# A change to a kernel

A Trainium2 kernel in Tile. Each change is traced through the code before it is run; then its result is given, and at the end why.

## The inputs

From the reference program:

~~~python
D_MODEL = 1024
BATCH = 1
SEQ = 1024
DEPTH = 1
A_HEADS = 16
A_KV_HEADS = 2
A_HEAD_DIM = 64
A_GROUP = A_HEADS // A_KV_HEADS
A_WIDTH = A_HEADS * A_HEAD_DIM
A_KV_WIDTH = A_KV_HEADS * A_HEAD_DIM
WINDOW = 128
BLOCK = 128
ROPE_THETA = 10000.0
B_HEADS = 4
B_QK_WIDTH = D_MODEL // 2
B_V_WIDTH = D_MODEL
B_KEY_DIM = B_QK_WIDTH // B_HEADS
B_VAL_DIM = B_V_WIDTH // B_HEADS
GATE_RANK = 16
GATE_TAU = 16.0
CHUNK = 64
EPS = 1e-5
NEG_INF = -1e30
IN_SPLITS = (A_WIDTH, A_KV_WIDTH, A_KV_WIDTH, A_WIDTH,
             B_QK_WIDTH, B_QK_WIDTH, B_V_WIDTH, B_V_WIDTH,
             GATE_RANK,
             D_MODEL, D_MODEL)
IN_WIDTH = (2 * A_WIDTH + 2 * A_KV_WIDTH + 2 * B_QK_WIDTH + 2 * B_V_WIDTH
            + GATE_RANK + 2 * D_MODEL)
kernel_name = 'hybrid_swa_sink_gla_gated_block'
_drawn_inputs = setup_inputs
def setup_inputs(seed: int = 0) -> dict:
    key = jax.random.key(seed)
    ks = jax.random.split(key, 13)
    f32 = jnp.float32
    def lin(k, shape, fan_in):
        return jax.random.normal(k, shape, f32) * (fan_in ** -0.5)
    x = jax.random.normal(ks[0], (BATCH, SEQ, D_MODEL), f32)
    positions = jnp.broadcast_to(jnp.arange(SEQ, dtype=jnp.int32)[None, :], (BATCH, SEQ))
    norm_w = 1.0 + 0.02 * jax.random.normal(ks[1], (DEPTH, D_MODEL), f32)
    w_in = lin(ks[2], (DEPTH, D_MODEL, IN_WIDTH), D_MODEL)
    a_sinks = 0.5 * jax.random.normal(ks[3], (DEPTH, A_HEADS), f32)
    b_gate_up = lin(ks[4], (DEPTH, GATE_RANK, B_QK_WIDTH), GATE_RANK)
    b_gate_bias = 0.1 * jax.random.normal(ks[5], (DEPTH, B_QK_WIDTH), f32)
    b_out_norm_w = 1.0 + 0.02 * jax.random.normal(ks[6], (DEPTH, B_VAL_DIM), f32)
    w_a_proj = lin(ks[7], (DEPTH, A_WIDTH, D_MODEL), A_WIDTH)
    w_b_proj = lin(ks[8], (DEPTH, B_V_WIDTH, D_MODEL), B_V_WIDTH)
    w_out = lin(ks[9], (DEPTH, D_MODEL, D_MODEL), D_MODEL)
    final_norm_w = 1.0 + 0.02 * jax.random.normal(ks[10], (D_MODEL,), f32)
    return {'x': x, 'positions': positions, 'norm_w': norm_w, 'w_in': w_in,
            'a_sinks': a_sinks, 'b_gate_up': b_gate_up, 'b_gate_bias': b_gate_bias,
            'b_out_norm_w': b_out_norm_w, 'w_a_proj': w_a_proj, 'w_b_proj': w_b_proj,
            'w_out': w_out, 'final_norm_w': final_norm_w}
def setup_inputs(seed=0):
    import zlib
    import numpy as np
    out = dict(_drawn_inputs(seed))
    spreads = {}
    factors = {'norm_w': 4.05,
     'a_sinks': 64.0,
     'b_gate_bias': 4.073,
     'b_out_norm_w': 24.323,
     'final_norm_w': 8.497}
    for name, (base, spread) in spreads.items():
        noise = np.random.default_rng([zlib.crc32(name.encode()), seed]).standard_normal(out[name].shape)
        drawn = base * np.exp(spread * noise) if base else spread * noise
        out[name] = __import__('jax').numpy.asarray(drawn.astype(out[name].dtype))
    for name, factor in factors.items():
        out[name] = (out[name] * factor).astype(out[name].dtype)
    return out
~~~

## The kernel

This version passes the check below. Parts that the changes do not touch are left out, as marked.

~~~python
from contextlib import ExitStack, contextmanager, nullcontext
import numpy as np
import concourse.bass as bass
import concourse.tile as tile
from concourse import mybir
from concourse._compat import with_exitstack
F32 = mybir.dt.float32
F32R = mybir.dt.float32r
I32 = mybir.dt.int32
AF = mybir.ActivationFunctionType
ALU = mybir.AluOpType
PSUM = bass.MemoryType.PSUM
DRAM = bass.MemoryType.DRAM
P = 128
T = 1024
D = 1024
NT = T // P
KT = D // P
TH = T // 512
EPS = 1e-5
NEG = -1e30
AH, AKV, AD = 16, 2, 64
BH, BK, BV = 4, 128, 256
RANK = 16
O_AQ, O_AK, O_AV, O_AG = 0, 1024, 1152, 1280
O_BQ, O_BK, O_BV, O_BG = 2304, 2816, 3328, 4352
O_LOW, O_MA, O_MB = 5376, 5392, 6416
C_ID, C_FREQ, C_LE, C_UP = 0, 128, 129, 257
C_KEEP, C_COLS = 257, 385
MAGIC = 12582912.0
def _constants():
    c = np.zeros((P, C_COLS), np.float32)
    r = np.arange(P)
    c[:, C_ID : C_ID + P] = np.eye(P)
    c[:, C_LE : C_LE + P] = r[:, None] <= r[None, :]
    c[:, C_UP : C_UP + P] = r[:, None] < r[None, :]
    freq = (10000.0 ** (-np.arange(32) / 32.0)).astype(np.float32)
    c[:, C_FREQ] = freq[r % 32]
    return c
def _turn_parts(k):
    from fractions import Fraction
    pi = Fraction(314159265358979323846264338327950288419716939937510582097494459, 10**62)
    f = Fraction(2**k) / (2 * pi)
    f -= round(f)
    hi = Fraction(round(f * 4096), 4096)
    return float(hi), float(f - hi)
@with_exitstack
def layer_kernel(ctx: ExitStack, tc: tile.TileContext, consts, x, positions, norm_w, w_in, a_sinks,
                 b_gate_up, b_gate_bias, b_out_norm_w, w_a_proj, w_b_proj, w_out, final_norm_w, out):
    nc = tc.nc
    def pool_of(**kw):
        return tc.tile_pool(reuse_waits="tile", **kw)
    w_in, x, out = w_in[0], x[0], out[0]
    w_a_proj, w_b_proj, w_out = w_a_proj[0], w_b_proj[0], w_out[0]
    const = ctx.enter_context(pool_of(name="const", bufs=1))
    wraw = ctx.enter_context(pool_of(name="wraw", bufs=2))
    wpart = ctx.enter_context(pool_of(name="wpart", bufs=3))
    spill = ctx.enter_context(pool_of(name="spill", bufs=1, space=DRAM))
    pj = ctx.enter_context(pool_of(name="pj", bufs=2, space=PSUM))
    psum = {}
    @contextmanager
    def banks(**bufs):
        with ExitStack() as c:
            for tag, n in bufs.items():
                psum[tag] = c.enter_context(pool_of(name=f"ps_{tag}", bufs=n, space=PSUM))
            yield
    def bank(tag):
        return psum[tag].tile([P, 512], F32, tag=tag, name=tag)
    psum["pj"] = pj
    sp_cum = spill.tile([BH * BK, T], F32, name="sp_cum")
    sp_oa = spill.tile([D, T], F32, name="sp_oa")
    sp_ob = spill.tile([D, T], F32, name="sp_ob")
    sp_ma = spill.tile([D, T], F32, name="sp_ma")
    sp_mb = spill.tile([D, T], F32, name="sp_mb")
    sp_bq = spill.tile([BH * BK, T], F32, name="sp_bq")
    sp_bk = spill.tile([BH * BK, T], F32, name="sp_bk")
    sp_bv = spill.tile([T, BH * BV], F32, name="sp_bv")
    sp_bg = spill.tile([BH * BV, T], F32, name="sp_bg")
    sp_t1 = spill.tile([D, T], F32, name="sp_t1")
    sp_rope = spill.tile([3, 32, T], F32, name="sp_rope")
    rest = [nc.gpsimd]
    def split_w(raw, h, l):
        nc.scalar.copy(h, raw)
        rest[0].tensor_sub(l, raw, h.bitcast(F32))
    def wtile(w, col):
        raw = wraw.tile([P, KT, P], F32, name="wr")
        nc.sync.dma_start(raw, w[:, col : col + P].rearrange("(k p) c -> p k c", p=P))
        h, l = (wpart.tile([P, KT * P], F32R, name=f"w{y}").rearrange("p (k c) -> p k c", k=KT) for y in "hl")
        split_w(raw, h, l)
        return [(h[:, 4 * i : 4 * i + 4, :], l[:, 4 * i : 4 * i + 4, :]) for i in range(2)]
    pace = []
    def half_product(p, w, m, start, stop):
        for k in range(4):
            with tc.issue_after(pace.pop(0)) if pace else nullcontext():
                for y, (a, b) in enumerate(((w[0], m[0]), (w[0], m[1]), (w[1], m[0]))):
                    nc.tensor.matmul(p, a[:, k, :], b[:, k, :], start=start and k == 0 and y == 0, skip_group_check=True,
                                     stop=stop and k == 3 and y == 2)
    def proj(w, m):
        p = bank("pj")
        for i in range(2):
            half_product(p, w[i], m[i], i == 0, i == 1)
        return p
    def rstd_of(pool, ss, n, width):
        r = pool.tile([P, width], F32, name="rstd")
        nc.gpsimd.tensor_scalar(r, ss, 1.0 / n, EPS, ALU.mult, ALU.add)
        nc.gpsimd.tensor_tensor(r, r, mhalf[:, :width], ALU.pow)
        return r
    big = ctx.enter_context(pool_of(name="big", bufs=1, side="right"))
    hctx = ExitStack()
    def slot(pool, tag, dt=F32R):
        return pool.tile([P, 4, 512], dt, tag=tag, name=tag)
    def halves():
        return [[[slot(big, f"o{4 * j + 2 * i + y}") for y in range(2)] for i in range(2)] for j in range(TH)]
    hT = halves()
    mwork = hctx.enter_context(pool_of(name="mwork", bufs=2, side="right"))
    cst = const.tile([P, C_KEEP], F32, name="cst")
    ident = cst[:, C_ID : C_ID + P]
    le = cst[:, C_LE : C_LE + P]
    mhalf = const.tile([P, 8], F32, name="mhalf")
    nc.gpsimd.memset(mhalf, -0.5)
    c1 = ExitStack()
    c1.enter_context(banks(sc=2, pt=2, av=2))
    with ExitStack() as cx:
        xp = cx.enter_context(pool_of(name="xp", bufs=3, side="right"))
        xp1 = cx.enter_context(pool_of(name="xp1", bufs=1, side="right"))
        nwb = xp1.tile([P, D], F32, name="nwb")
        xts = []
        for t in range(NT):
            xt = xp1.tile([P, D], F32, name=f"xt{t}")
            nc.sync.dma_start(xt, x[t * P : (t + 1) * P, :])
            xts.append(xt)
            if t == 0:
                nc.sync.dma_start(cst[:, :P], consts[:, :P])
                nc.sync.dma_start(nwb, norm_w.to_broadcast([P, D]))
            if t == 3:
                w_first = wtile(w_in, O_MA)
        for t in range(NT):
            xt = xts[t]
            junk = xp.tile([P, D], F32, name="junk", bufs=1)
            ss = xp.tile([P, 1], F32, name="ss")
            nc.scalar.activation(junk, xt, AF.Square, accum_out=ss)
            r = rstd_of(xp, ss, D, 1)
            nc.vector.scalar_tensor_tensor(xt, xt, r, nwb, ALU.mult, ALU.mult)
            for half in range(2):
                p = bank("sc" if half else "pt")
                for k in range(4):
                    kk = half * 4 + k
                    nc.tensor.transpose(p[:, k * P : (k + 1) * P], xt[:, kk * P : (kk + 1) * P], ident)
                pv = p.rearrange("p (k t) -> p k t", k=4)
                hs, ls = (y[:, :, t % 4 * P : t % 4 * P + P] for y in hT[t // 4][half])
                nc.scalar.copy(hs, pv)
                nc.vector.tensor_sub(ls, pv, hs.bitcast(F32))
    gctx = ExitStack()
    lp = gctx.enter_context(pool_of(name="lp", bufs=1, side="right"))
    rctx = ExitStack()
    rp = rctx.enter_context(pool_of(name="rp", bufs=1, side="right"))
    sctx = ExitStack()
    tp = sctx.enter_context(pool_of(name="tp", bufs=1))
    t1, t2, t3, t4 = ([tp.tile([P, 4, 512], F32R, name=f"t{i}{y}") for y in "hl"] for i in range(1, 5))
    b11, b21 = hT[0]
    b12, b22 = hT[1]
    def f(m, y, k):
        return m[y][:, k, :].bitcast(F32)
    def t_sums():
        with pool_of(name="tb", bufs=2) as tb:
            for k in range(4):
                def t_split(m, r):
                    nc.scalar.copy(m[0][:, k, :], r)
                    nc.gpsimd.tensor_sub(m[1][:, k, :], r, f(m, 0, k))
                def difference(m, a, b):
                    r = tb.tile([P, 512], F32, name="tr")
                    r2 = tb.tile([P, 512], F32, name="tr2")
                    nc.vector.tensor_sub(r, f(a, 0, k), f(b, 0, k))
                    nc.vector.tensor_sub(r2, f(a, 1, k), f(b, 1, k))
                    nc.vector.tensor_add(r, r, r2)
                    t_split(m, r)
                    return r
                def less(m, a, r):
                    nc.vector.tensor_sub(r, f(a, 0, k), r)
                    nc.vector.tensor_add(r, r, f(a, 1, k))
                    t_split(m, r)
                r = difference(t1, b12, b11)
                less(t2, b22, r)
                less(t4, b21, r)
                difference(t3, b22, b12)
    nc.sync.dma_start(cst[:, P:], consts[:, P:C_KEEP])
    upf = rp.tile([P, P], F32, name="upf")
    nc.sync.dma_start(upf, consts[:, C_UP:])
    sinks = const.tile([P, AH], F32, name="sinks")
    nc.sync.dma_start(sinks, a_sinks.to_broadcast([P, AH]))
    pos = rp.tile([P, 256], I32, name="pos")
    for g in range(4):
        nc.sync.dma_start(pos[g * 32 : g * 32 + 32, :], positions[:, g * 256 : g * 256 + 256].to_broadcast([32, 256]))
    lwr = rp.tile([P, KT, RANK], F32, name="lwr")
    nc.sync.dma_start(lwr, w_in[:, O_LOW : O_LOW + RANK].rearrange("(k p) c -> p k c", p=P))
    lw = rp.tile([P, KT, P], F32R, name="lw")
    nc.vector.memset(lw[:, :, 2 * RANK :].bitcast(F32), 0.0)
    nc.vector.tensor_copy(lw[:, :, :RANK], lwr)
    nc.vector.tensor_sub(lw[:, :, RANK : 2 * RANK], lwr, lw[:, :, :RANK].bitcast(F32))
    gur = rp.tile([P, BH * BK], F32, name="gur")
    for g in range(8):
        nc.sync.dma_start(gur[g * 16 : g * 16 + 16, :], b_gate_up[0])
    gu = lp.tile([P, BH * BK], F32R, name="gu")
    gut = rp.tile([P, BH * BK], F32R, name="gut")
# ... lines 205 to 207 left out
    gbias = lp.tile([P, BH], F32, name="gbias")
    nc.sync.dma_start(gbias, b_gate_bias[0].rearrange("(h e) -> e h", h=BH))
    bnw = lp.tile([P, 2], F32, name="bnw")
    nc.sync.dma_start(bnw, b_out_norm_w[0].rearrange("(v p) -> p v", p=P))
    nc.vector.tensor_scalar_mul(bnw, bnw, 0.25 * BK**-0.5)
    run = lp.tile([P, 512], F32, name="run")
    nc.gpsimd.memset(run, 1.0)
    nc.gpsimd.memset(run[:, ::P], 0.0)
    def m_tiles(cs, w=None):
        w = w or [wtile(w_in, O_MA + c * P) for c in cs]
        for th in range(TH):
            for c, wc in zip(cs, w):
                p = proj(wc, hT[th])
                m = mwork.tile([P, 512], F32, name="gt")
                nc.scalar.activation(m, p, AF.Tanh, scale=0.5)
                nc.sync.dma_start(sp_ma[c * P : (c + 1) * P, th * 512 : th * 512 + 512], m)
    fillers = list(range(8))
    def silu2(pool, name, w, th, bufs=None):
        p = proj(w, hT[th])
        t = mwork.tile([P, 512], F32, name="gt")
        nc.scalar.activation(t, p, AF.Tanh, scale=0.5)
        g = pool.tile([P, 512], F32, name=name, bufs=bufs)
        nc.vector.scalar_tensor_tensor(g, t, 1.0, p, ALU.add, ALU.mult)
        return g
    m_tiles([fillers.pop(0)], [w_first])
    low = lp.tile([P, T], F32R, name="low")
    for th in range(TH):
        sl = slice(th * 512, th * 512 + 512)
        p = bank("pj")
        for k in range(KT):
            for y in range(2):
                nc.tensor.matmul(p, lw[:, k, :], hT[th][k // 4][y][:, k % 4, :], start=k == 0 and y == 0,
                                 stop=k == KT - 1 and y == 1)
        for o in (0, 64):
            nc.scalar.copy(low[o : o + 32, sl], p[0:32, :])
            nc.vector.tensor_sub(low[o + 32 : o + 64, sl], p[0:32, :], low[0:32, sl].bitcast(F32))
    t_sums()
    ang = rp.tile([P, 256], F32, name="ang")
    nc.vector.tensor_copy(ang, pos)
    nc.vector.tensor_scalar_mul(ang, ang, cst[:, C_FREQ : C_FREQ + 1])
    digits = []
    for i, k in enumerate((22, 11, 0)):
        d = rp.tile([P, 256], F32, name=f"dig{i}")
        nc.vector.tensor_scalar(d, ang, 2.0**-k, MAGIC, ALU.mult, ALU.add)
        nc.vector.tensor_scalar(d, d, MAGIC, None, ALU.subtract)
        nc.vector.scalar_tensor_tensor(ang, d, -(2.0**k), ang, ALU.mult, ALU.add)
        digits.append((d, *_turn_parts(k)))
    turns = rp.tile([P, 256], F32, name="turns")
    rnd = rp.tile([P, 256], F32, name="rnd")
    def reduce_turns():
        nc.vector.tensor_scalar(rnd, turns, MAGIC, None, ALU.add)
        nc.vector.tensor_scalar(rnd, rnd, MAGIC, None, ALU.subtract)
        nc.vector.tensor_sub(turns, turns, rnd)
    nc.vector.tensor_scalar_mul(turns, digits[0][0], digits[0][1])
    for d, hi, lo in digits[1:]:
        nc.vector.scalar_tensor_tensor(turns, d, hi, turns, ALU.mult, ALU.add)
    reduce_turns()
    for d, hi, lo in digits:
        nc.vector.scalar_tensor_tensor(turns, d, lo, turns, ALU.mult, ALU.add)
    hi0, lo0 = _turn_parts(0)
    nc.vector.scalar_tensor_tensor(turns, ang, hi0 + lo0, turns, ALU.mult, ALU.add)
    trig = [rp.tile([P, 256], F32, name=f"trig{i}") for i in range(3)]
    two_pi = float(np.float32(2 * np.pi))
    pi_lo = float(np.nextafter(np.float32(np.pi), np.float32(0)))
    for i in range(2):
        if i == 1:
            nc.vector.tensor_scalar(turns, turns, 0.25, None, ALU.add)
        reduce_turns()
        a = rp.tile([P, 256], F32, name="rad")
        nc.vector.tensor_scalar(a, turns, two_pi, pi_lo, ALU.mult, ALU.min)
        nc.vector.tensor_scalar(a, a, -pi_lo, None, ALU.max)
        nc.scalar.activation(trig[i], a, AF.Sin)
    nc.vector.tensor_scalar_mul(trig[2], trig[0], -1.0)
    for i in range(3):
        for g in range(4):
            nc.sync.dma_start(sp_rope[i, :, g * 256 : g * 256 + 256], trig[i][g * 32 : g * 32 + 32, :])
    caus = const.tile([P, P], I32, name="caus")
    nc.vector.tensor_copy(caus, le)
    up = const.tile([P, 2, P], I32, name="up")
    for h in range(2):
        nc.vector.tensor_copy(up[:, h, :], upf)
    cend = const.tile([P, BH, 2 * NT], F32, name="cend")
    neg = const.tile([P, 1], F32, name="neg")
    nc.vector.memset(neg, NEG)
    for _ in range(3):
        m_tiles([fillers.pop(0)])
    rctx.close()
    c1.close()
    slots = []
    def part(raw, n):
        if n == 256:
            slots.clear()
            h, l = (wpart.tile([P, KT * P], F32R, name=f"w{y}") for y in "hl")
        else:
            if not slots:
                two = [wpart.tile([P, KT * P], F32R, name=f"w{y}") for y in "hl"]
                slots.extend([[y[:, i * 512 : i * 512 + 512] for y in two] for i in (1, 0)])
            h, l = slots.pop()
        h, l = (y.rearrange("p (k c) -> p k c", k=4) for y in (h, l))
        split_w(raw, h, l)
        return h, l
    def token_product(p, w, m, t, start, stop):
        for k in range(4):
            for y, (i, j) in enumerate(((0, 0), (1, 0), (0, 1))):
                nc.tensor.matmul(p, m[i][:, k, t * P : t * P + P], w[j][:, k, :], start=start and k == 0 and y == 0, skip_group_check=True,
                                 stop=stop and k == 3 and y == 2)
    def seven_products(raw, tset, n, u_pool, dest, emit, order, early=None, fine=False, after=None):
        (a11, a21), (a12, a22) = raw
        b11, b21, t4, t2, t3, t1, b22 = tset
        nb = n // P
        w = {i: part(r, n) for i, r in ((1, a11), (2, a12), (6, a22))}
        nc.vector.tensor_add(a22, a21, a22)
        nc.vector.tensor_sub(a21, a11, a21)
        nc.vector.tensor_sub(a11, a22, a11)
        nc.vector.tensor_sub(a12, a12, a11)
        by = {1: (b11, a11), 2: (b21, a12), 3: (t2, a11), 4: (t1, a22), 5: (t3, a21), 6: (t4, a22), 7: (b22, a12)}
        x, u = {}, {}
        def like(p, o):
            return p.rearrange("p (t c) -> p t c", t=2) if len(o.shape) == 3 else p
        def product(i, b):
            if n == P:
                half_product(x[i][b], w[i], by[i][0], i not in (3, 5, 7), i not in (1, 3, 4))
            else:
                for t in range(2):
                    token_product(x[i][b][:, t * 256 : t * 256 + 256], w[i], by[i][0], 2 * b + t,
                                  t == 0 and i not in (3, 5, 7), t == 1 and i not in (1, 3, 4))
        def give(a, th, i, j):
            for b in range(nb):
                o = dest(a, th, b)
                nc.vector.tensor_add(o, like(u[i][b], o), like(x[j][b], o))
                emit(o, a, th, b)
        for i in order:
            if i not in w:
                w[i] = part(by[i][1], n)
            x[i] = x[{3: 1, 5: 1, 7: 4}[i]] if i in (3, 5, 7) else [bank("sj") for b in range(nb)]
            if i == 7 and fine:
                break
            for b in range(nb):
                product(i, b)
            if i in (1, 3, 5):
                u[i] = [u_pool.tile([P, 512], F32, name=f"u{i}") for b in range(nb)]
                for b in range(nb):
                    nc.scalar.copy(u[i][b], x[i][b])
                    if i == 3 and early:
                        early(u[i][b], 0, 1, b)
            if i == 2:
                give(0, 0, 1, 2)
            if i in (4, 5) and 4 in x and 5 in u:
                give(1, 1, 5, 4)
            if i in (5, 6) and 6 in x and 5 in u:
                give(1, 0, 5, 6)
            if i == 7:
                give(0, 1, 3, 7)
            if after:
                after(i)
        if fine:
            for b in range(nb):
                o = dest(0, 1, b)
                for t in range(2):
                    c = slice(t * 256, t * 256 + 256)
                    token_product(x[7][b][:, c], w[7], b22, 2 * b + t, False, t == 1)
                    nc.vector.tensor_add(o[:, t, :], u[3][b][:, c], x[7][b][:, c])
                    emit(o, 0, 1, b, (t,))
    sctx.enter_context(banks(sj=6))
    sr = sctx.enter_context(pool_of(name="sr", bufs=4))
    up_ = sctx.enter_context(pool_of(name="up_", bufs=2))
    def log_gate(hd, th):
        p = bank("pj")
        sl = slice(th * 512, th * 512 + 512)
        nc.tensor.matmul(p, gu[:, hd * BK : hd * BK + BK], low[:, sl], start=True, stop=True)
        gx = up_.tile([P, 512], F32, name="u3")
        ge = up_.tile([P, 512], F32, name="u1")
        bias = gbias[:, hd : hd + 1]
        nc.scalar.activation(ge, p, AF.Abs, bias=bias)
        nc.vector.tensor_scalar(gx, p, bias, 0.0, ALU.add, ALU.min)
        nc.scalar.activation(ge, ge, AF.Exp, scale=-1.0)
        nc.scalar.activation(ge, ge, AF.Ln, bias=1.0)
        nc.vector.tensor_sub(gx, gx, ge)
        nc.vector.tensor_tensor_scan(ge, run, gx, 0.0, ALU.mult, ALU.add)
        ends = cend[:, hd, th * 8 : th * 8 + 8]
        nc.vector.tensor_copy(ends, ge[:, 63::64])
        nc.vector.tensor_sub(gx.rearrange("p (n t) -> p n t", n=4), ge.rearrange("p (n t) -> p n t", n=4),
                             ends[:, ::2].rearrange("p (n t) -> p n t", t=1).to_broadcast([P, 4, P]))
        nc.sync.dma_start(sp_cum[hd * BK : hd * BK + BK, sl], gx)
    def pair(col, n, emit):
        raw = []
        for i in range(2):
            rows = w_in[i * 512 : i * 512 + 512, :]
            if n == P:
                r = sr.tile([P, 4, 256], F32, name="sraw")
                nc.sync.dma_start(r, rows[:, col : col + 256].rearrange("(k p) c -> p k c", p=P))
                raw.append([r[:, :, :P], r[:, :, P:]])
            else:
                raw.append([sr.tile([P, 4, 256], F32, name="sraw") for a in range(2)])
                for a in range(2):
                    c = col + a * n
                    nc.sync.dma_start(raw[i][a], rows[:, c : c + n].rearrange("(k p) c -> p k c", p=P))
        seven_products(raw, (b11, b21, t4, t2, t3, t1, b22), n, up_,
                       lambda a, th, b: up_.tile([P, 512], F32, name="c"), emit,
                       range(1, 8) if n == P else (1, 2, 6, 3, 5, 4, 7))
    def keep(sp, row, mode=None):
        def emit(c, a, th, b):
            if mode == "tanh":
                nc.scalar.activation(c, c, AF.Tanh, scale=0.5)
            elif mode == "silu":
                t = mwork.tile([P, 512], F32, name="gt")
                nc.scalar.activation(t, c, AF.Tanh, scale=0.5)
                nc.vector.scalar_tensor_tensor(c, t, 1.0, c, ALU.add, ALU.mult)
                nc.gpsimd.tensor_scalar_mul(c, c, bnw[:, a : a + 1])
            elif mode in ("up", "down"):
                t = mwork.tile([P, 512], F32, name="gt")
                r = row + a * P
                nc.sync.dma_start(t, sp_cum[r : r + P, th * 512 : th * 512 + 512])
                nc.scalar.activation(t, t, AF.Exp, scale=1.0 / 16.0 if mode == "up" else -1.0 / 16.0)
                nc.gpsimd.tensor_mul(c, c, t)
            if mode == "token":
                t = th * 512 + b * 256
                nc.sync.dma_start(sp[t : t + 256, row + a * BV : row + a * BV + BV].rearrange("(t p) c -> p t c", p=P),
                                  c.rearrange("p (t c) -> p t c", t=2))
            else:
                nc.sync.dma_start(sp[row + a * P : row + a * P + P, th * 512 : th * 512 + 512], c)
        return emit
    for c in range(0, 8, 2):
        pair(O_MB + c * P, P, keep(sp_mb, c * P, "tanh"))
        for th in range(TH):
            log_gate(c // 2, th)
    for c in range(0, BH, 2):
# ... lines 435 to 442 left out
    with ExitStack() as c2:
        c2.enter_context(banks(sc=3, pt=1, av=2))
# ... lines 445 to 448 left out
        cos = ap0.tile([P, T], F32, name="cos")
        sin = ap0.tile([P, T], F32, name="sin")
# ... lines 451 to 453 left out
        def rope(w, th):
            sl = slice(th * 512, th * 512 + 512)
            p = proj(w, hT[th])
            q = ap0.tile([P, 512], F32, name="q", bufs=2)
            nc.scalar.copy(q, p)
            qs = ap0.tile([P, 512], F32, name="qs", bufs=2)
# ... lines 460 to 466 left out
        kk = [[(aps if g else ap0).tile([P, NT + 1, P], F32R, name=f"k{g}{x}") for x in "hl"] for g in range(AKV)]
# ... lines 468 to 471 left out
        for th in range(TH):
# ... lines 473 to 481 left out
        vv = ap1.tile([P, NT, AKV, 2 * AD], F32R, name="vv")
        dv = ap1.tile([P, NT, AKV, 2 * AD], F32R, name="dv")
        vctx = ExitStack()
        vpool = vctx.enter_context(pool_of(name="vpool", bufs=1, side="right"))
        vfs = vpool.tile([P, NT + 1, AKV, AD], F32, name="vfs")
        nc.gpsimd.memset(vfs[:, 0], 0.0)
        w = wtile(w_in, O_AV)
        for th in range(TH):
            p = proj(w, hT[th])
            vt = ap0.tile([P, 512], F32, name="q", bufs=2)
# ... lines 492 to 502 left out
            dd = ap0.tile([P, 4, AKV, AD], F32, name="qs", bufs=2)
# ... lines 504 to 509 left out
        def q_half(w, th):
            r = rope(w, th)
            qa = aps.tile([P, 512], F32R, name="qa", bufs=3)
            qb = aps.tile([P, 512], F32R, name="qb", bufs=3)
            nc.scalar.copy(qa[0:64, :], r[0:64, :])
            nc.scalar.copy(qb[64:128, :], r[64:128, :])
            nc.vector.tensor_sub(qa[64:128, :], r[0:64, :], qa[0:64, :].bitcast(F32))
            nc.vector.tensor_sub(qb[0:64, :], r[64:128, :], qb[64:128, :].bitcast(F32))
            return qa, qb
        def attend(i, th, qs, ag):
            kv = i // 4
            h0 = 2 * i
            oa = ap.tile([P, 512], F32, name="oa", bufs=2)
            for u in range(2):
                nm = ap.tile([P, 4], F32, name="nm")
                den = ap.tile([P, 4], F32, name="den")
                sm = ap.tile([P, 4, P + 1], F32, name="sm", bufs=2)
# ... lines 527 to 556 left out
                parts = [ap.tile([P, 4, P], F32R, name=nm_, bufs=2) for nm_ in ("ph", "pl", "ch", "cl")]
# ... lines 558 to 571 left out
                fo = ap.tile([P, 256], F32, name="fo", bufs=2)
# ... lines 573 to 581 left out
        def prep(i):
            w = wtile(w_in, O_AQ + i * P)
            q = [q_half(w, th) for th in range(TH)]
            w = wtile(w_in, O_AG + i * P)
            return q, [silu2(ap, "ag", w, th, bufs=3) for th in range(TH)]
# ... lines 587 to 597 left out
    c3.enter_context(banks(av=4, sc=1, pt=1))
    hpa, bp1, bpe, bps, hpv, bp, hp = (c3.enter_context(pool_of(name=nm, bufs=n)) for nm, n in (
        ("hpa", 4), ("bp1", 1), ("bpe", 3), ("bps", 3), ("hpv", 4), ("bp", 3), ("hp", 4)))
    def split(pool, name, x, width, copy, sub, bufs=None):
        h, l = (pool.tile([P, width], F32R, name=name + y, bufs=bufs) for y in "hl")
        copy(h, x)
        sub(l, x, h.bitcast(F32))
        return h, l
    def three(p, a, b, start, stop):
        for y, (i, j) in enumerate(((0, 0), (0, 1), (1, 0))):
            nc.tensor.matmul(p, a[i], b[j], start=start and y == 0, stop=stop and y == 2)
    att_buf = [bp1.tile([P, P], F32, name=f"att{i}") for i in range(4)]
    for a in att_buf:
        nc.gpsimd.memset(a, 0.0)
    def half_bank(tag):
        return bank(tag)[:, :256]
    cend_ = cend.rearrange("p h (n e) -> p h n e", e=2)
    dec = [bp1.tile([P, BH, NT], F32, name=f"dec{i}") for i in range(3)]
    nc.vector.tensor_sub(dec[2], cend_[:, :, :, 1], cend_[:, :, :, 0])
    for d, c in zip(dec, (cend_[:, :, :, 0], cend_[:, :, :, 1], dec[2])):
        nc.scalar.activation(d, c, AF.Exp, scale=1.0 / 16.0)
    def gla_loads(hd, th):
        sl = slice(th * 512, th * 512 + 512)
        ks, vs = slice(hd * BK, (hd + 1) * BK), slice(hd * BV, (hd + 1) * BV)
        qT = hpa.tile([P, 512], F32, name="bq")
        kT = hpa.tile([P, 512], F32, name="bk")
        nc.sync.dma_start(qT, sp_bq[ks, sl])
        nc.sync.dma_start(kT, sp_bk[ks, sl])
        kp = hpa.tile([P, 512], F32, name="kp")
        nc.gpsimd.tensor_mul(kp.rearrange("p (n t) -> p n t", n=4), kT.rearrange("p (n t) -> p n t", n=4),
                             dec[2][:, hd, th * 4 : th * 4 + 4].rearrange("p (n t) -> p n t", t=1).to_broadcast([P, 4, P]))
        bg = hp.tile([P, 2, 512], F32, name="bg")
# ... lines 630 to 633 left out
    def gla_step(hd, t, qT, kT, kp, q_, bg):
        t4 = t % 4
        ts_ = slice(t4 * P, t4 * P + P)
        av = bank("av")
# ... lines 638 to 642 left out
        at = att_buf[2 * (hd % 2) + t % 2]
        nc.vector.copy_predicated(at[:, 64:], caus[:, 64:], a_[:, 64:P])
        nc.vector.copy_predicated(at[:64, :64], caus[:64, :64], a_[:64, :64])
        vr = hpv.tile([P, BV], F32, name="vr")
# ... lines 647 to 649 left out
        S = state[hd]
        three(o, split(bps, "at", at, P, nc.scalar.copy, nc.vector.tensor_sub), v_, True, t == 0)
        if t:
            mid, end = (d[:, hd, t : t + 1] for d in dec[:2])
            Sh, Sl = (bps.tile([P, BV], F32R, name=y) for y in ("Sh", "Sl"))
# ... lines 655 to 657 left out
        if t < NT - 1:
            si = half_bank("sc")
            three(si, ktok, v_, True, True)
            S2 = bp.tile([P, BV], F32, name=f"S{hd % 2}", bufs=2)
# ... lines 662 to 666 left out
        ss = bp.tile([P, 1], F32, name="bss")
        on = bp.tile([P, BV], F32, name="on")
        nc.scalar.activation(on, o, AF.Square, accum_out=ss)
        r = rstd_of(bp, ss, BV * BK, 1)
        nc.scalar.activation(on, o, AF.Copy, scale=r)
# ... lines 672 to 678 left out
    def gla(h0):
        for th in range(TH):
            ins = [gla_loads(h0 + i, th) for i in range(2)]
            for t4 in range(4):
                for i in range(2):
                    gla_step(h0 + i, th * 4 + t4, *ins[i])
# ... lines 685 to 696 left out
    with pool_of(name="raws", bufs=3, side="right") as raws:
        for th in range(TH):
            for k in range(KT):
                raw = raws.tile([P, 512], F32, name="oraw")
# ... lines 701 to 707 left out
    def ya(c, th, w):
        sl = slice(th * 512, th * 512 + 512)
        m = yw.tile([P, 512], F32, name="ym")
        nc.sync.dma_start(m, sp_ma[c * P : (c + 1) * P, sl])
        p = proj(w, oa[th])
        t1 = yw.tile([P, 512], F32, name="yt")
        nc.vector.scalar_tensor_tensor(t1, m, 1.0, p, ALU.add, ALU.mult)
        nc.sync.dma_start(sp_t1[c * P : (c + 1) * P, sl], t1)
    bs = lctx.enter_context(pool_of(name="bs", bufs=1))
    lctx.enter_context(banks(sj=6))
    def block(y):
        return [slot(bs, f"b{2 * y + x}") if y < 5 else slot(big, f"o{2 * y + x - 10}") for x in range(2)]
    def split_block(m, k, r):
        nc.scalar.copy(m[0][:, k, :], r)
        nc.vector.tensor_sub(m[1][:, k, :], r, f(m, 0, k))
    def ya_tiles(cs):
        w = [wtile(w_a_proj, c * P) for c in cs]
        for th in range(TH):
            for c, wc in zip(cs, w):
                ya(c, th, wc)
    ya_tiles((0, 1, 2))
    rest[0] = nc.vector
    up_ = lctx.enter_context(pool_of(name="up2", bufs=2))
    sr = lctx.enter_context(pool_of(name="sr2", bufs=2))
    rctx = ExitStack()
    rp = rctx.enter_context(pool_of(name="rp2", bufs=7, side="right"))
    def raw_block(k, i, th):
        r = rp.tile([P, 512], F32, name="r")
        row = (4 * i + k) * P
        nc.sync.dma_start(r, sp_ob[row : row + P, th * 512 : th * 512 + 512])
        return r
    ob = [block(y) for y in range(5)]
    for k in range(4):
# ... lines 741 to 744 left out
        t2 = rp.tile([P, 512], F32, name="r")
# ... lines 746 to 754 left out
    def last_blocks(i):
        if i < 3:
            for k in (2 * i - 2, 2 * i - 1):
                r11, r12 = (raw_block(k, 0, th) for th in range(TH))
                nc.vector.tensor_sub(r12, r12, r11)
                split_block(ob[5], k, r12)
        if i == 3:
            for k in range(4):
                split_block(ob[6], k, raw_block(k, 1, 1))
    ring = [0]
    def raw_tile():
        ring[0] += 1
        return (wraw, wraw, sr, sr)[(ring[0] - 1) % 4].tile([P, KT, P], F32, name="wr")
# ... lines 768 to 770 left out
    def sums(i):
        y = {1: 0, 2: 1, 3: 3, 4: 5, 5: 4, 6: 2, 7: 6}[i]
        mt[y] = block(y)
        def diff(k):
            t2s.append(rp.tile([P, 512], F32, name="r"))
            nc.vector.tensor_sub(t2s[k], c12[k], c21[k])
            nc.vector.tensor_sub(c11[k], c11[k], t2s[k])
# ... lines 778 to 799 left out
    for k in range(4):
# ... lines 801 to 806 left out
        def merge(o, a, th, b):
            c = (4 * a + k) * P
            m = yw.tile([P, 512], F32, name="ym")
            t = yw.tile([P, 512], F32, name="yt")
            for y, sp in ((m, sp_mb), (t, sp_t1)):
                nc.sync.dma_start(y, sp[c : c + P, th * 512 : th * 512 + 512])
            nc.vector.scalar_tensor_tensor(o, m, 1.0, o, ALU.add, ALU.mult)
            nc.vector.tensor_add(o, o, t)
# ... lines 815 to 820 left out
    fnw = zw.tile([P, D], F32, name="fnw", bufs=1)
    ssq = zw.tile([P, NT, 4], F32, name="ssq", bufs=1)
    nc.sync.dma_start(fnw, final_norm_w[None, :].to_broadcast([P, D]))
    def finish(t, cs, zc):
        ss = zw.tile([P, 1], F32, name="zs")
        nc.vector.reduce_sum(ss, ssq[:, t, :], axis=mybir.AxisListType.X)
        r = rstd_of(zw, ss, D, 1)
        z0, z1 = (z[h][t // 4][:, t % 4, :] for h in range(2))
        nc.scalar.activation(z0, z0, AF.Copy, scale=r)
        nc.sync.dma_start(out[t * P : (t + 1) * P, :512], z0)
        nc.vector.scalar_tensor_tensor(zc, zc, r, fnw[:, cs], ALU.mult, ALU.mult)
        o = 768 - cs.start
        nc.vector.tensor_scalar_mul(z1[:, o : o + 256], z1[:, o : o + 256], r)
        nc.sync.dma_start(out[t * P : (t + 1) * P, 512:], z1)
    for h in range(2):
# ... lines 836 to 840 left out
        def residual(u, a, th, b):
            xr = zw.tile([P, 2, 256], F32, name="xr")
            t0 = (th * 4 + b * 2) * P
            c0 = h * 512 + a * 256
            nc.sync.dma_start(xr, x[t0 : t0 + 256, c0 : c0 + 256].rearrange("(t p) c -> p t c", p=P))
            if len(u.shape) == 2:
                u = u.rearrange("p (t c) -> p t c", t=2)
            nc.vector.tensor_add(u, u, xr)
        def norm(o, a, th, b, ts=(0, 1)):
            cs = slice(h * 512 + a * 256, h * 512 + a * 256 + 256)
            if a == 1 or th == 0:
                residual(o, a, th, b)
            for t in ts:
                tok = th * 4 + b * 2 + t
                junk = zw.tile([P, 256], F32, name="zj", bufs=1)
                nc.scalar.activation(junk, o[:, t, :], AF.Square, accum_out=ssq[:, tok, 2 * h + a : 2 * h + a + 1])
                if h == 1 and a == 1 - th:
                    finish(tok, cs, o[:, t, :])
                else:
                    nc.vector.tensor_mul(o[:, t, :], o[:, t, :], fnw[:, cs])
        seven_products([[w[i, a] for a in range(2)] for i in range(2)], [mt[y] for y in range(7)], 256, up_,
                       lambda a, th, b: z[h][th][:, 2 * b : 2 * b + 2, a * 256 : a * 256 + 256], norm,
                       (1, 2, 6, 3, 5, 4, 7) if h else (1, 2, 4, 6, 3, 5, 7), early=residual, fine=h == 1)
    lctx.close()
_INS = ["x", "positions", "norm_w", "w_in", "a_sinks", "b_gate_up", "b_gate_bias", "b_out_norm_w",
        "w_a_proj", "w_b_proj", "w_out", "final_norm_w"]
_TC = dict(schedule_with_timeline_sim=True)
_OUTS = [((1, T, D), "float32")]
def kernel(**inputs):
# ... lines 870 to 873 left out
    for name in ["consts"] + _INS:
        a = _constants() if name == "consts" else np.ascontiguousarray(inputs[name])
        arrays[f"in_{name}_dram"] = a
        args.append(nc.dram_tensor(f"in_{name}_dram", a.shape, mybir.dt.from_np(a.dtype), kind="ExternalInput").ap())
    for i, (shape, dtype) in enumerate(_OUTS):
        dt = mybir.dt.from_np(np.dtype(dtype))
        args.append(nc.dram_tensor(f"out_{i}_dram", shape, dt, kind="ExternalOutput").ap())
# ... lines 881 to 885 left out
~~~

## The check

Each version is built for the chip and then run in the instruction-level simulator with its race detector on. The run must end, and the outputs must be finite and agree with the reference within bounds. A version can fail by a data race, a semaphore race, a deadlock, NaN or inf, wrong values, a read of memory that it has not written, or a refusal by the build. The simulator fills memory that was never written with NaN and refuses most reads of bytes that still belong to an earlier tile. Tile gives a tile its slot at its first write; tiles of one tag take their slots in the order in which the code first writes them, while other ready work may be reordered; a deadlock over slots is found when the kernel is built.

## Change 1, to the kernel above

~~~diff
--- before.py
+++ after.py
@@ -113,6 +113,8 @@
         return [[[slot(big, f"o{4 * j + 2 * i + y}") for y in range(2)] for i in range(2)] for j in range(TH)]
     hT = halves()
     mwork = hctx.enter_context(pool_of(name="mwork", bufs=2, side="right"))
+    gctx = ExitStack()
+    rt = gctx.enter_context(pool_of(name="rt", bufs=1, side="right"))
     cst = const.tile([P, C_KEEP], F32, name="cst")
     ident = cst[:, C_ID : C_ID + P]
     le = cst[:, C_LE : C_LE + P]
@@ -124,17 +126,18 @@
         xp = cx.enter_context(pool_of(name="xp", bufs=3, side="right"))
         xp1 = cx.enter_context(pool_of(name="xp1", bufs=1, side="right"))
         nwb = xp1.tile([P, D], F32, name="nwb")
-        xts = []
-        for t in range(NT):
-            xt = xp1.tile([P, D], F32, name=f"xt{t}")
-            nc.sync.dma_start(xt, x[t * P : (t + 1) * P, :])
-            xts.append(xt)
-            if t == 0:
-                nc.sync.dma_start(cst[:, :P], consts[:, :P])
-                nc.sync.dma_start(nwb, norm_w.to_broadcast([P, D]))
-            if t == 3:
-                w_first = wtile(w_in, O_MA)
-        for t in range(NT):
+        xts = [xp1.tile([P, D], F32, name=f"xt{t}") for t in range(NT)]
+        def load(t):
+            nc.sync.dma_start(xts[t], x[t * P : (t + 1) * P, :])
+        load(0)
+        nc.sync.dma_start(cst[:, :P], consts[:, :P])
+        nc.sync.dma_start(nwb, norm_w.to_broadcast([P, D]))
+        load(1)
+        w_first = [wtile(w_in, O_MA)]
+        load(2)
+        load(3)
+        w_first.append(wtile(w_in, O_MA + P))
+        def token_tile(t):
             xt = xts[t]
             junk = xp.tile([P, D], F32, name="junk", bufs=1)
             ss = xp.tile([P, 1], F32, name="ss")
@@ -150,12 +153,28 @@
                 hs, ls = (y[:, :, t % 4 * P : t % 4 * P + P] for y in hT[t // 4][half])
                 nc.scalar.copy(hs, pv)
                 nc.vector.tensor_sub(ls, pv, hs.bitcast(F32))
-    gctx = ExitStack()
+        def m_half(c, w, th, tag="pj"):
+            p = bank(tag)
+            for i in range(2):
+                half_product(p, w[i], hT[th][i], i == 0, i == 1)
+            m = mwork.tile([P, 512], F32, name="gt")
+            nc.scalar.activation(m, p, AF.Tanh, scale=0.5)
+            nc.sync.dma_start(sp_ma[c * P : (c + 1) * P, th * 512 : th * 512 + 512], m)
+        for t in range(4):
+            token_tile(t)
+        for t in range(4, NT):
+            load(t)
+        w_first.append(wtile(w_in, O_MA + 2 * P))
+        for t in range(4, NT):
+            if t < 7:
+                m_half(t - 4, w_first[t - 4], 0)
+            token_tile(t)
     lp = gctx.enter_context(pool_of(name="lp", bufs=1, side="right"))
     rctx = ExitStack()
     rp = rctx.enter_context(pool_of(name="rp", bufs=1, side="right"))
     sctx = ExitStack()
     tp = sctx.enter_context(pool_of(name="tp", bufs=1))
+    sr = sctx.enter_context(pool_of(name="sr", bufs=4))
     t1, t2, t3, t4 = ([tp.tile([P, 4, 512], F32R, name=f"t{i}{y}") for y in "hl"] for i in range(1, 5))
     b11, b21 = hT[0]
     b12, b22 = hT[1]
@@ -166,7 +185,7 @@
             for k in range(4):
                 def t_split(m, r):
                     nc.scalar.copy(m[0][:, k, :], r)
-                    nc.gpsimd.tensor_sub(m[1][:, k, :], r, f(m, 0, k))
+                    nc.vector.tensor_sub(m[1][:, k, :], r, f(m, 0, k))
                 def difference(m, a, b):
                     r = tb.tile([P, 512], F32, name="tr")
                     r2 = tb.tile([P, 512], F32, name="tr2")
@@ -188,7 +207,7 @@
     nc.sync.dma_start(upf, consts[:, C_UP:])
     sinks = const.tile([P, AH], F32, name="sinks")
     nc.sync.dma_start(sinks, a_sinks.to_broadcast([P, AH]))
-    pos = rp.tile([P, 256], I32, name="pos")
+    pos = rt.tile([P, 256], I32, name="pos")
     for g in range(4):
         nc.sync.dma_start(pos[g * 32 : g * 32 + 32, :], positions[:, g * 256 : g * 256 + 256].to_broadcast([32, 256]))
     lwr = rp.tile([P, KT, RANK], F32, name="lwr")
@@ -221,7 +240,7 @@
                 m = mwork.tile([P, 512], F32, name="gt")
                 nc.scalar.activation(m, p, AF.Tanh, scale=0.5)
                 nc.sync.dma_start(sp_ma[c * P : (c + 1) * P, th * 512 : th * 512 + 512], m)
-    fillers = list(range(8))
+    fillers = list(range(4, 8))
     def silu2(pool, name, w, th, bufs=None):
         p = proj(w, hT[th])
         t = mwork.tile([P, 512], F32, name="gt")
@@ -229,11 +248,13 @@
         g = pool.tile([P, 512], F32, name=name, bufs=bufs)
         nc.vector.scalar_tensor_tensor(g, t, 1.0, p, ALU.add, ALU.mult)
         return g
-    m_tiles([fillers.pop(0)], [w_first])
+    for c in range(3):
+        m_half(c, w_first[c], 1)
+    t_sums()
     low = lp.tile([P, T], F32R, name="low")
     for th in range(TH):
         sl = slice(th * 512, th * 512 + 512)
-        p = bank("pj")
+        p = bank("av")
         for k in range(KT):
             for y in range(2):
                 nc.tensor.matmul(p, lw[:, k, :], hT[th][k // 4][y][:, k % 4, :], start=k == 0 and y == 0,
@@ -241,46 +262,6 @@
         for o in (0, 64):
             nc.scalar.copy(low[o : o + 32, sl], p[0:32, :])
             nc.vector.tensor_sub(low[o + 32 : o + 64, sl], p[0:32, :], low[0:32, sl].bitcast(F32))
-    t_sums()
-    ang = rp.tile([P, 256], F32, name="ang")
-    nc.vector.tensor_copy(ang, pos)
-    nc.vector.tensor_scalar_mul(ang, ang, cst[:, C_FREQ : C_FREQ + 1])
-    digits = []
-    for i, k in enumerate((22, 11, 0)):
-        d = rp.tile([P, 256], F32, name=f"dig{i}")
-        nc.vector.tensor_scalar(d, ang, 2.0**-k, MAGIC, ALU.mult, ALU.add)
-        nc.vector.tensor_scalar(d, d, MAGIC, None, ALU.subtract)
-        nc.vector.scalar_tensor_tensor(ang, d, -(2.0**k), ang, ALU.mult, ALU.add)
-        digits.append((d, *_turn_parts(k)))
-    turns = rp.tile([P, 256], F32, name="turns")
-    rnd = rp.tile([P, 256], F32, name="rnd")
-    def reduce_turns():
-        nc.vector.tensor_scalar(rnd, turns, MAGIC, None, ALU.add)
-        nc.vector.tensor_scalar(rnd, rnd, MAGIC, None, ALU.subtract)
-        nc.vector.tensor_sub(turns, turns, rnd)
-    nc.vector.tensor_scalar_mul(turns, digits[0][0], digits[0][1])
-    for d, hi, lo in digits[1:]:
-        nc.vector.scalar_tensor_tensor(turns, d, hi, turns, ALU.mult, ALU.add)
-    reduce_turns()
-    for d, hi, lo in digits:
-        nc.vector.scalar_tensor_tensor(turns, d, lo, turns, ALU.mult, ALU.add)
-    hi0, lo0 = _turn_parts(0)
-    nc.vector.scalar_tensor_tensor(turns, ang, hi0 + lo0, turns, ALU.mult, ALU.add)
-    trig = [rp.tile([P, 256], F32, name=f"trig{i}") for i in range(3)]
-    two_pi = float(np.float32(2 * np.pi))
-    pi_lo = float(np.nextafter(np.float32(np.pi), np.float32(0)))
-    for i in range(2):
-        if i == 1:
-            nc.vector.tensor_scalar(turns, turns, 0.25, None, ALU.add)
-        reduce_turns()
-        a = rp.tile([P, 256], F32, name="rad")
-        nc.vector.tensor_scalar(a, turns, two_pi, pi_lo, ALU.mult, ALU.min)
-        nc.vector.tensor_scalar(a, a, -pi_lo, None, ALU.max)
-        nc.scalar.activation(trig[i], a, AF.Sin)
-    nc.vector.tensor_scalar_mul(trig[2], trig[0], -1.0)
-    for i in range(3):
-        for g in range(4):
-            nc.sync.dma_start(sp_rope[i, :, g * 256 : g * 256 + 256], trig[i][g * 32 : g * 32 + 32, :])
     caus = const.tile([P, P], I32, name="caus")
     nc.vector.tensor_copy(caus, le)
     up = const.tile([P, 2, P], I32, name="up")
@@ -289,10 +270,49 @@
     cend = const.tile([P, BH, 2 * NT], F32, name="cend")
     neg = const.tile([P, 1], F32, name="neg")
     nc.vector.memset(neg, NEG)
-    for _ in range(3):
-        m_tiles([fillers.pop(0)])
+    m_tiles([3])
     rctx.close()
     c1.close()
+    def rotary_tables():
+        ang = rt.tile([P, 256], F32, name="ang")
+        nc.vector.tensor_copy(ang, pos)
+        nc.vector.tensor_scalar_mul(ang, ang, cst[:, C_FREQ : C_FREQ + 1])
+        digits = []
+        for i, k in enumerate((22, 11, 0)):
+            d = rt.tile([P, 256], F32, name=f"dig{i}")
+            nc.vector.tensor_scalar(d, ang, 2.0**-k, MAGIC, ALU.mult, ALU.add)
+            nc.vector.tensor_scalar(d, d, MAGIC, None, ALU.subtract)
+            nc.vector.scalar_tensor_tensor(ang, d, -(2.0**k), ang, ALU.mult, ALU.add)
+            digits.append((d, *_turn_parts(k)))
+        turns = rt.tile([P, 256], F32, name="turns")
+        rnd = rt.tile([P, 256], F32, name="rnd")
+        def reduce_turns():
+            nc.vector.tensor_scalar(rnd, turns, MAGIC, None, ALU.add)
+            nc.vector.tensor_scalar(rnd, rnd, MAGIC, None, ALU.subtract)
+            nc.vector.tensor_sub(turns, turns, rnd)
+        nc.vector.tensor_scalar_mul(turns, digits[0][0], digits[0][1])
+        for d, hi, lo in digits[1:]:
+            nc.vector.scalar_tensor_tensor(turns, d, hi, turns, ALU.mult, ALU.add)
+        reduce_turns()
+        for d, hi, lo in digits:
+            nc.vector.scalar_tensor_tensor(turns, d, lo, turns, ALU.mult, ALU.add)
+        hi0, lo0 = _turn_parts(0)
+        nc.vector.scalar_tensor_tensor(turns, ang, hi0 + lo0, turns, ALU.mult, ALU.add)
+        trig = [rt.tile([P, 256], F32, name=f"trig{i}") for i in range(3)]
+        two_pi = float(np.float32(2 * np.pi))
+        pi_lo = float(np.nextafter(np.float32(np.pi), np.float32(0)))
+        for i in range(2):
+            if i == 1:
+                nc.vector.tensor_scalar(turns, turns, 0.25, None, ALU.add)
+            reduce_turns()
+            a = rt.tile([P, 256], F32, name="rad")
+            nc.vector.tensor_scalar(a, turns, two_pi, pi_lo, ALU.mult, ALU.min)
+            nc.vector.tensor_scalar(a, a, -pi_lo, None, ALU.max)
+            nc.scalar.activation(trig[i], a, AF.Sin)
+        nc.vector.tensor_scalar_mul(trig[2], trig[0], -1.0)
+        for i in range(3):
+            for g in range(4):
+                nc.sync.dma_start(sp_rope[i, :, g * 256 : g * 256 + 256], trig[i][g * 32 : g * 32 + 32, :])
     slots = []
     def part(raw, n):
         if n == 256:
@@ -311,7 +331,7 @@
             for y, (i, j) in enumerate(((0, 0), (1, 0), (0, 1))):
                 nc.tensor.matmul(p, m[i][:, k, t * P : t * P + P], w[j][:, k, :], start=start and k == 0 and y == 0, skip_group_check=True,
                                  stop=stop and k == 3 and y == 2)
-    def seven_products(raw, tset, n, u_pool, dest, emit, order, early=None, fine=False, after=None):
+    def seven_products(raw, tset, n, u_pool, dest, emit, order=None, early=None, fine=False, after=None):
         (a11, a21), (a12, a22) = raw
         b11, b21, t4, t2, t3, t1, b22 = tset
         nb = n // P
@@ -326,19 +346,60 @@
             return p.rearrange("p (t c) -> p t c", t=2) if len(o.shape) == 3 else p
         def product(i, b):
             if n == P:
-                half_product(x[i][b], w[i], by[i][0], i not in (3, 5, 7), i not in (1, 3, 4))
+                half_product(x[i][b], w[i], by[i][0], not order or i not in (3, 5, 7), not order or i not in (1, 3, 4))
             else:
                 for t in range(2):
                     token_product(x[i][b][:, t * 256 : t * 256 + 256], w[i], by[i][0], 2 * b + t,
-                                  t == 0 and i not in (3, 5, 7), t == 1 and i not in (1, 3, 4))
+                                  t == 0 and (not order or i not in (3, 5, 7)),
+                                  t == 1 and (not order or i not in (1, 3, 4)))
         def give(a, th, i, j):
             for b in range(nb):
                 o = dest(a, th, b)
                 nc.vector.tensor_add(o, like(u[i][b], o), like(x[j][b], o))
                 emit(o, a, th, b)
-        for i in order:
+        def ahead(i):
             if i not in w:
                 w[i] = part(by[i][1], n)
+        def alone(i, following=None):
+            ahead(i)
+            x[i] = [bank("sj") for b in range(nb)]
+            for b in range(nb):
+                product(i, b)
+            if following:
+                ahead(following)
+        def total(name, i, j):
+            o = [u_pool.tile([P, 512], F32, name=name) for b in range(nb)]
+            for b in range(nb):
+                nc.vector.tensor_add(o[b], u[i][b], x[j][b])
+            return o
+        def copied(name, i):
+            o = [u_pool.tile([P, 512], F32, name=name) for b in range(nb)]
+            for b in range(nb):
+                nc.scalar.copy(o[b], x[i][b])
+            return o
+        if not order:
+            alone(1)
+            u[1] = copied("u1", 1)
+            alone(2, 3)
+            give(0, 0, 1, 2)
+            alone(6)
+            u[6] = copied("u6", 6)
+            alone(3, 5)
+            u[3] = total("u1", 1, 3)
+            alone(5, 4)
+            u[5] = total("u3", 3, 5)
+            for b in range(nb):
+                o = dest(1, 0, b)
+                nc.vector.tensor_add(o, like(u[6][b], o), like(u[5][b], o))
+                emit(o, 1, 0, b)
+            alone(4, 7)
+            u[4] = total("u1", 3, 4)
+            give(1, 1, 5, 4)
+            alone(7)
+            give(0, 1, 4, 7)
+            return
+        for i in order:
+            ahead(i)
             x[i] = x[{3: 1, 5: 1, 7: 4}[i]] if i in (3, 5, 7) else [bank("sj") for b in range(nb)]
             if i == 7 and fine:
                 break
@@ -369,7 +430,6 @@
                     nc.vector.tensor_add(o[:, t, :], u[3][b][:, c], x[7][b][:, c])
                     emit(o, 0, 1, b, (t,))
     sctx.enter_context(banks(sj=6))
-    sr = sctx.enter_context(pool_of(name="sr", bufs=4))
     up_ = sctx.enter_context(pool_of(name="up_", bufs=2))
     def log_gate(hd, th):
         p = bank("pj")
@@ -403,8 +463,7 @@
                     c = col + a * n
                     nc.sync.dma_start(raw[i][a], rows[:, c : c + n].rearrange("(k p) c -> p k c", p=P))
         seven_products(raw, (b11, b21, t4, t2, t3, t1, b22), n, up_,
-                       lambda a, th, b: up_.tile([P, 512], F32, name="c"), emit,
-                       range(1, 8) if n == P else (1, 2, 6, 3, 5, 4, 7))
+                       lambda a, th, b: up_.tile([P, 512], F32, name="c"), emit)
     def keep(sp, row, mode=None):
         def emit(c, a, th, b):
             if mode == "tanh":
@@ -431,6 +490,8 @@
         pair(O_MB + c * P, P, keep(sp_mb, c * P, "tanh"))
         for th in range(TH):
             log_gate(c // 2, th)
+        if c == 2:
+            rotary_tables()
     for c in range(0, BH, 2):
         pair(O_BQ + c * P, P, keep(sp_bq, c * P, "up"))
         pair(O_BK + c * P, P, keep(sp_bk, c * P, "down"))
~~~

### Trace

1. Hunks in order.
 - `rt` pool (right side, bufs=1) opens in `gctx`, before `xp`.
 - The x loads are regrouped into `load(t)`; `w_first` becomes a list of three `wtile` results (tags `wh`, `wl`, bufs=3).
 - `m_half` does one half of an MA column tile in `pj`; it is placed between token tiles.
 - `sr` opens earlier, between `tp` and `tb`.
 - `t_split` subtracts on the Vector engine.
 - `pos` moves to `rt`; `fillers` becomes 4..7; `t_sums()` moves before `low`; `low` uses bank `av`.
 - The rope arithmetic becomes `rotary_tables()`, called at `c == 2`, with its tiles in `rt`.
 - `seven_products` gets `order=None` with `alone`, `total`, `copied`; tag `u6` is new, `u5` leaves `up_`.
 - `pair` no longer passes an order.

2. Token phase. At t=4, `m_half(0, w_first[0], 0)` reads `hT[0][i]`. Are all 512 columns written? Token tiles 0 to 3 write `t % 4 * P` = 0, 128, 256, 384 of `hT[0]`. At t=5 and 6 columns c=1 and 2 run, and `w_first` already has three entries. The th=1 half runs after token 7 through `m_half(c, w_first[c], 1)`. Then `m_tiles([3])` does column 3, and 4..7 stay in `fillers`. Eight columns, each covered once.

3. Slots of `wpart` there. Three live weight pairs take exactly three slots of `wh` and of `wl`. The fourth `wtile`, inside `m_tiles([3])`, waits for `w_first[0]`, whose last reader is `m_half(0, ..., 1)`, earlier in the code. The third raw tile in `wraw` (bufs=2) waits only for the split of the first. No cycle.

4. Pool nesting. On the right the order is `big`, `mwork`, `rt`, then `xp` and `xp1`, which close, then `lp`, `rp`. `rctx` closes above `lp`, so `rt` and `lp` remain together in `gctx`. On the left, `tb` opens and closes above `sr`. `upf` and `lw` still live in `rp`; their readers all stand before `rctx.close()`. Only rope tiles moved out of it.

5. Space at `t_sums`. Left: const about 2,976, `wraw` 8,192, `wpart` 24,576, `tp` 65,536, `sr` 16,384, `tb` 8,192, giving 125,856. Right: `big` 65,536, `mwork` 4,096, `rt` 11 KiB = 11,264, `lp` about 8,256, `rp` 9,216, giving 98,368. The total is 224,224 bytes. The Trainium skill's SBUF page gives 224 KiB (229,376) active and about 208 KiB after a 16 KiB DMA scratch. Does this exceed the usable limit? The passing code's last phase holds const 2,976, `wraw` 8,192, `wpart` 24,576, `bs` 81,920, `up2` 12,288, `sr2` 8,192, `big` 65,536 and `rp2` 14,336, which is 218,016, plus `yw` with at least 4,096. That is already above 208 KiB (212,992), so the limit in this build is not 208 KiB. The new peak is about 2 KiB above the proven floor of 222,112; `yw` with two buffers would prove 226,208. A small risk of refusal remains.

6. Legality. `nc.vector.tensor_sub(m[1][:, k, :], r, f(m, 0, k))` takes two SBUF inputs starting at partition 0. `low` reads `bank("av")`, open in `c1` until `c1.close()`. `total` adds an SBUF tile to a PSUM bank: one PSUM input, which the skill's PSUM page allows. `give(1, 1, 5, 4)` is the same kind.

7. Rope. `rotary_tables` reads `pos` and `cst`, both still allocated. `rad` is taken twice with one buffer; the first is freed by its `Sin`. `sp_rope` is written before the `cos` and `sin` tiles of the later section are created. Their loads are left out, but program order precedes them.

8. Algebra of the new path, with Pi for product i. The old chain accumulates 3 and 5 onto P1, and 7 onto P4. New: `u[3]` = P1+P3, `u[5]` = P1+P3+P5, `u[4]` = P1+P3+P4. Outputs: (0,0) = P1+P2; (1,0) = P6+`u[5]`; (1,1) = `u[5]`+P4; (0,1) = `u[4]`+P7. All equal the old ones. With `not order`, each product has its own start and stop, so each group sets its first flag in its own bank.

9. Slots of `up_` (bufs=2 per tag) for n=128, nb=1. `copied("u1", 1)` takes slot A. `total("u1", 1, 3)` takes slot B and reads A. `total("u1", 3, 4)` needs A, whose last reader was the add into B, already past. It then reads B. `u3` and `u6` have one tile each. This closes.

10. The same for n=256, nb = `n // P` = 2. `copied("u1", 1)` writes two tiles, u1[0] in slot A and u1[1] in slot B. `give(0, 0, 1, 2)` reads both, without ending their use. Then `total("u1", 1, 3)` creates two more tiles of tag `u1` and runs `nc.vector.tensor_add(o[b], u[i][b], x[j][b])`. For b=0 this is the first write of o[0], so it needs a slot of `u1`. Can either be free? A is released only after every reader of u1[0], and this very add reads u1[0]. B is released after every reader of u1[1], and its last reader is the b=1 add, which writes o[1], first written after o[0]. The add waits for a slot that only the add, or its successor, can free.

11. Does n=256 reach this path? `pair` has the branch `raw.append([sr.tile([P, 4, 256], ...) for a in range(2)])` for n other than 128, and its removed order expression had a separate tuple for that case. Mode `"token"` in `keep` steps `b * 256` and writes rows of width BV=256 into a token-major scratch such as `sp_bv`. The call itself lies in left-out lines 435 to 442. The printed token branch has a purpose only with it. The old code gave 1, 3 and 5 separate tags, two tiles each, so two buffers sufficed. The later 256-wide call passes an explicit order and avoids the new path.

12. Remaining slots for n=256. `total("u3", 3, 5)` takes two fresh `u3` slots and finds no live ones. `total("u1", 3, 4)` would repeat the cycle of step 10. `sj` has six banks, and each `alone` takes two after earlier readers have finished. `wpart` takes w1, w2, w6 and then w3 after product 1: no cycle.

13. Weighing. The fault in step 10 is certain on every schedule once the 256-wide pair is built, and a slot cycle is found at the build. The space risk of step 5 is lesser. The forecast is a deadlock over the `u1` slots.

Verdict before the run: it deadlocks (chance of passing: 6 in 100).

### Result

The version deadlocked.

~~~text
DeadlockException: Deadlock detected!
Tile wr_3878 (needed by I-3879, InstDMACopy from kernel.py::87) is waiting for a slot of tag 'wr' (without tag= or offset=, a tile's tag is its name) of pool 'wraw' (bufs=2); all of that tag's slots are held by wr_3686, wr_3785.
Tile u1_3019 (needed by I-3021, InstTensorTensor from kernel.py::373) is waiting for a slot of tag 'u1' (without tag= or offset=, a tile's tag is its name) of pool 'up_' (bufs=2); all of that tag's slots are held by u1_2847, u1_2848.
Tile sj_3151 (needed by I-3153, InstMatmult from kernel.py::332) is waiting for a slot of tag 'sj' (without tag= or offset=, a tile's tag is its name) of pool 'ps_sj' (bufs=6); all of that tag's slots are held by sj_2965, sj_2966, sj_3023, sj_3024, sj_3087, sj_3088.
Tile wh_3223 (needed by I-3225, InstTensorCopy from kernel.py::83) is waiting for a slot of tag 'wh' (without tag= or offset=, a tile's tag is its name) of pool 'wpart' (bufs=3); all of that tag's slots are held by wh_3137, wh_3215, wh_3219.
If the tiles on a line above must be live at the same time, raise bufs= for their tag or give some of them another tag.
  line 942, in kernel: with tile.TileContext(nc, **_TC) as tc:
~~~

## Trying a fix

Step 10 found it: u1_3019, needed at line 373, is the first total of a 256-wide pair, and u1_2847 and u1_2848 are its own inputs. Step 12 names the repeat with P4. A repair must reuse the `u1` tiles; the `sj`, `wh` and, likely, `wr` waits follow.

~~~diff
--- before.py
+++ after.py
@@ -369,5 +369,5 @@
                 ahead(following)
         def total(name, i, j):
-            o = [u_pool.tile([P, 512], F32, name=name) for b in range(nb)]
+            o = u[i] if name == "u1" else [u_pool.tile([P, 512], F32, name=name) for b in range(nb)]
             for b in range(nb):
                 nc.vector.tensor_add(o[b], u[i][b], x[j][b])
~~~

P1 is last read alone by `give(0, 0, 1, 2)`, and P1+P3 is copied into the `u3` total before P4 is added over it, so both sums may be formed in place. Each call then takes nb tiles of `u1`, `u3` and `u6`, at most two per tag. No space is added. The 224,224 bytes of step 5, and `rt` staying open into left-out phases, remain the risks; they look small against a closed slot cycle. Chance of passing: 87 in 100.

The patched version passed the check.

The pass confirms that the `u1` slots were the fault and that the waits on `sj`, `wh` and `wr` hid no second deadlock; the patched version was not run on a chip. The patch cures the fault for the check. The sentence before the patch that a repair must reuse the `u1` tiles is too strict: the message also offers a larger `bufs` or another tag, which would take more space, and neither was tried. The patch gives up separate tiles for P1, P1+P3 and P1+P3+P4: each sum overwrites its operand after that operand's other readers. No other printed place needs mending, though `name == "u1"` now means "in place".

## Why change 1 failed

The rule that decides is the stated one: a tile gets its slot at its first write, in code order per tag, and the slot comes back only after the earlier tile's last reader. With nb=2 the add for b=0 reads one of the two holders, and the other is read by the add for b=1, whose own new tile comes after that of b=0. Neither slot can therefore come back before the add for b=0 has written, and that add waits for a slot. Before the change `u1`, `u3` and `u5` each had a tag, and the sums were accumulated in PSUM. With n=128 one tile per sum fits in two slots.

On a chip. The build stops while the instructions are being ordered, so no program exists and nothing reaches a chip.

The trace in hindsight. The forecast of a deadlock was right. Steps 10 and 12 decided it, and they hold. Step 12's second cycle, in `total("u1", 3, 4)`, was not reached by the failing run; it follows from the code, and the patched version removes it by the same line. Step 11 inferred the 256-wide call from the printed token branch, since the call is left out; two holders from one `copied` call agree with nb=2. Step 2's use of columns 4 to 7 and step 7's `cos` and `sin` loads rested on left-out lines. Step 5's space doubt is settled: the patched version keeps these pools and passed.

To carry over. When a helper allocates its result under the same tag as an operand it reads, count the tiles for the widest call (here nb=2) against `bufs`: each old one stays live until the add that reads it has run, and that add first needs a slot for its own result.
